# A change to a kernel

A Trainium2 kernel in raw Bass for eight cores. Each change is traced through the code before it is run; then its result is given, and at the end why.

## The inputs

From the reference program:

~~~python
D_MODEL = 1024
BATCH = 32
SEQ = 256
DEPTH = 1
DEC_BATCH = 8
DEC_SEQ = 4096
PAST_LEN = 512
GRID_W = 64
D_RNN = 1024
RNN_HEADS = 16
RNN_HEAD_DIM = D_RNN // RNN_HEADS
CONV_W = 4
CONV_LEFT = 2
LRU_C = 8.0
D_GMLP = 1024
GMLP_GROUPS = 8
GMLP_GROUP_DIM = D_GMLP // GMLP_GROUPS
CHUNK = 128
D_FF = 2816
N_MOD = 9
EPS = 1e-6
IN_COLS = 2 * D_RNN + 2 * D_GMLP + 2 * D_MODEL
IN_SPLITS = (D_RNN, 2 * D_RNN, 2 * D_RNN + D_GMLP, 2 * D_RNN + 2 * D_GMLP,
             2 * D_RNN + 2 * D_GMLP + D_MODEL)
kernel_name = "hybrid_rglru_gmlp_diffusion_step"
def setup_inputs(seed: int = 0) -> dict:
    key = jax.random.key(seed)
    ks = jax.random.split(key, 40)
    nrm = lambda k, shape, s: jax.random.normal(k, shape, jnp.float32) * s
    gain = lambda k, shape: 1.0 + 0.02 * jax.random.normal(k, shape, jnp.float32)
    L = DEPTH
    a0 = jax.random.uniform(ks[18], (L, 2, D_RNN), jnp.float32, 0.9, 0.999)
    return {
        "x_prompt": nrm(ks[0], (BATCH, SEQ, D_MODEL), 1.0),
        "x_sample": nrm(ks[1], (DEC_BATCH, DEC_SEQ, D_MODEL), 1.0),
        "state_rnn_fwd": nrm(ks[2], (DEC_BATCH, DEPTH, D_RNN), 1.0),
        "state_rnn_bwd": nrm(ks[3], (DEC_BATCH, DEPTH, D_RNN), 1.0),
        "c": nrm(ks[4], (DEC_BATCH, D_MODEL), 1.0),
        "c_ctx": nrm(ks[5], (D_MODEL,), 1.0),
        "w_mod": nrm(ks[6], (L, D_MODEL, N_MOD * D_MODEL), D_MODEL ** -0.5),
        "b_mod": nrm(ks[7], (L, N_MOD * D_MODEL), 0.02),
        "norm1": gain(ks[8], (L, D_MODEL)),
        "norm2": gain(ks[9], (L, D_MODEL)),
        "norm3": gain(ks[10], (L, D_MODEL)),
        "ff1_gate": nrm(ks[11], (L, D_MODEL, D_FF), D_MODEL ** -0.5),
        "ff1_up": nrm(ks[12], (L, D_MODEL, D_FF), D_MODEL ** -0.5),
        "ff1_down": nrm(ks[13], (L, D_FF, D_MODEL), D_FF ** -0.5),
        "w_in": nrm(ks[14], (L, D_MODEL, IN_COLS), D_MODEL ** -0.5),
        "conv_w": nrm(ks[15], (L, CONV_W, D_RNN), CONV_W ** -0.5),
        "conv_b": nrm(ks[16], (L, D_RNN), 0.02),
        "w_r": nrm(ks[17], (L, 2, RNN_HEADS, RNN_HEAD_DIM, RNN_HEAD_DIM), RNN_HEAD_DIM ** -0.5),
        "b_r": nrm(ks[19], (L, 2, D_RNN), 0.02),
        "w_i": nrm(ks[20], (L, 2, RNN_HEADS, RNN_HEAD_DIM, RNN_HEAD_DIM), RNN_HEAD_DIM ** -0.5),
        "b_i": nrm(ks[21], (L, 2, D_RNN), 0.02),
        "lam": jnp.log(a0 / (1.0 - a0)),
        "gmlp_norm": gain(ks[22], (L, D_GMLP)),
        "w_s": nrm(ks[23], (L, GMLP_GROUPS, CHUNK, CHUNK), CHUNK ** -0.5),
        "b_s": gain(ks[24], (L, GMLP_GROUPS, CHUNK)),
        "w_br": nrm(ks[25], (L, D_RNN, D_MODEL), D_RNN ** -0.5),
        "w_bg": nrm(ks[26], (L, D_GMLP, D_MODEL), D_GMLP ** -0.5),
        "w_out": nrm(ks[27], (L, D_MODEL, D_MODEL), D_MODEL ** -0.5),
        "ff2_gate": nrm(ks[28], (L, D_MODEL, D_FF), D_MODEL ** -0.5),
        "ff2_up": nrm(ks[29], (L, D_MODEL, D_FF), D_MODEL ** -0.5),
        "ff2_down": nrm(ks[30], (L, D_FF, D_MODEL), D_FF ** -0.5),
        "norm_f": gain(ks[31], (D_MODEL,)),
    }
~~~

## The kernel

This version passes the check below. Parts that the changes do not touch are left out, as marked.

~~~python
import contextlib
import math
import numpy as np
import concourse.bass as bass
import concourse.mybir as mybir
from concourse.bass_utils import run_bass_kernel_spmd
F32 = mybir.dt.float32
BF16 = mybir.dt.bfloat16
I32 = mybir.dt.int32
AF = mybir.ActivationFunctionType
ALU = mybir.AluOpType
D = 1024
DFF = 2816
NJ = DFF // 128
NT = 10
EPS = 1e-6
# ... lines 17 to 22 stand in the diff
    def __init__(self, vb, f):
        self.vb = vb
        self.f = f
    def get(self):
        return self.f(self.vb.b)
class VB:
# ... lines 29 to 33 left out
def res(x):
    return x.get() if isinstance(x, Lazy) else x
class Prog:
    ENG = ("pe", "act", "dve", "pool", "sp")
    def __init__(self):
        self.ops = []
# ... lines 40 to 43 left out
        self.first = False
        self.groups = {}
    def add(self, eng, emit, reads=(), writes=(), dma=False, dur=0.1, tbl=None, cost=0.0, vbs=()):
        i = len(self.ops)
        deps = set()
        lw = self.last_w
        rd = self.readers
        for k in reads:
            j = lw.get(k)
            if j is not None:
                deps.add(j)
        for k in writes:
            j = lw.get(k)
            if j is not None:
                deps.add(j)
            r = rd.get(k)
            if r:
                deps.update(r)
        deps.discard(i)
        for k in reads:
            r = rd.get(k)
            if r is None:
                r = rd[k] = []
            r.append(i)
        for k in writes:
            lw[k] = i
            rd[k] = []
        for v in vbs:
            v.left += 1
        g = self.grp if eng == "act" and tbl is not None else None
        if g is not None:
            n = self.groups.setdefault(g, [0, 0])
            n[1] += 1
            if self.first:
# ... lines 78 to 84 stand in the diff
        left = [0] * n
        for i, op in enumerate(ops):
            left[i] = len(op["deps"])
            for d in op["deps"]:
                succ[d].append(i)
        ready = {e: [] for e in self.ENG}
        rt = [0.0] * n
# ... lines 92 to 103 left out
        def at(e, i):
# ... lines 105 to 122 left out
        while len(order) < n:
# ... lines 124 to 141 left out
            t0, e = best
# ... lines 143 to 161 left out
            dur = op["dur"]
# ... lines 163 to 176 left out
            end = t0 + dur
            free[e] = end
            if op["dma"]:
                st = max(end, dma_free)
                dma_free = st + op["cost"]
                end = dma_free + dma_lat
            for v in op["vbs"]:
                v.left -= 1
                v.users.append(i)
                if v.left == 0:
                    banks.append((end + lat, v.b, v))
            order.append(i)
# ... lines 189 to 196 stand in the diff
            newpos[i] = p
        out = []
        for i in order:
            op = ops[i]
            op["deps"] = {newpos[d] for d in op["deps"]}
            out.append(op)
        self.ops = out
        self.end = max(free.values())
    def build(self, nc, stack, dma_ring):
        ops = self.ops
# ... lines 207 to 221 left out
        for i, op in enumerate(ops):
# ... lines 223 to 225 left out
            for d in sorted(op["deps"], reverse=True):
# ... lines 227 to 237 left out
                waits.append(d)
# ... lines 239 to 266 left out
        def run(engname, eng):
            for i, op in enumerate(ops):
                if op["eng"] != engname:
                    continue
                for d in op["waits"]:
                    sem, val, _ = ops[d]["sig"]
                    eng.wait_ge(sem, val)
# ... lines 274 to 277 left out
            if engname in dsem:
                n = n_dma[engname]
                K = dma_ring[engname]
                for j in range(min(n, K)):
                    last_n = ((n - 1 - j) // K) * K + j
                    eng.wait_ge(dsem[engname][j], 16 * (last_n // K + 1))
# ... lines 284 to 298 left out
def build_nc():
    nc = bass.Bass("TRN2", target_bir_lowering=False)
    P = Prog()
    def din(name, shape):
        return nc.dram_tensor(name, list(shape), F32, kind="ExternalInput").ap()
    def dout(name, shape):
        return nc.dram_tensor(name, list(shape), F32, kind="ExternalOutput").ap()
    def dscr(name, shape, dt):
        return nc.dram_tensor(name, list(shape), dt, kind="Internal").ap()
    xin = din("xin", [NT, 128, 4096])
    vecs = din("vecs", [128, 256])
    gvb_d = din("gvb", [128, D])
    bs_d = din("bs", [1, D])
# ... lines 312 to 316 left out
    PIECES = {"mod": (18, 4096), "gu1": (11, 4096), "wd1": (8, 2816), "wx": (2, 4096), "wg": (2, 4096),
              "wv": (2, 4096), "wu": (2, 4096), "f1": (4, 4096), "f2": (4, 4096), "wo": (2, 4096),
              "gu2": (11, 4096), "wd2": (8, 2816)}
    WSRC = {k: din("w_" + k, [n, 128, m]) for k, (n, m) in PIECES.items()}
    WSCR = {k: dscr("s_" + k, [n, 128, m], BF16) for k, (n, m) in PIECES.items() if k != "mod"}
# ... lines 322 to 328 left out
    with contextlib.ExitStack() as top:
        INFO = {}
        cur = [16640]
        def al(name, shape, dt, at=None):
            n = int(np.prod(shape[1:])) * (2 if dt == BF16 else 4)
            off = cur[0] if at is None else at
            if at is None:
                cur[0] += (n + GR - 1) // GR * GR
            h = nc.alloc_sbuf_tensor_at(name, list(shape), dt, offset=off)
            INFO[h[:].name] = (off, 2 if dt == BF16 else 4)
            return h
        PS = top.enter_context(nc.psum_tensor("PS", [128, 8, 512], F32))
        psname = PS[:].name
        def keys(ap):
            if isinstance(ap, Lazy):
                return [("vb", ap.vb.i)]
            st = ap.ap
            row = st[0][0]
            lo = hi = ap.offset % row
            for step, n in st[1:]:
                d = step * (n - 1)
                if d < 0:
                    lo += d
                else:
                    hi += d
            base, sz = INFO[ap.name]
            return range((base + lo * sz) // GR, (base + hi * sz + sz - 1) // GR + 1)
        def ks(*aps):
            out = []
            for a in aps:
                if a is not None and not isinstance(a, (int, float)):
                    out.extend(keys(a))
            return out
        def vbs(*aps):
            return tuple({a.vb.i: a.vb for a in aps if isinstance(a, Lazy)}.values())
        def cols(ap):
            ap = ap.f(0) if isinstance(ap, Lazy) else ap
            n = 1
            for _, m in ap.ap[1:]:
                n *= m
            return n
# ... lines 370 to 373 left out
        def bank(v):
            return Lazy(v, lambda b: PS[:, b, :])
        def bankc(v, lo, hi):
            return Lazy(v, lambda b: PS[:, b, lo:hi])
        def mm(out, pairs, rd, start=True, stop=True, claim=(), before=None):
            def emit(e):
                n = len(pairs)
                ins = None
                o = res(out)
                for i, (l, rh) in enumerate(pairs):
                    ins = e.matmul(o, lhsT=l, rhs=rh, start=(start and i == 0), stop=(stop and i == n - 1))
                return ins
            P.add("pe", emit, ks(*rd) + ([("vo", before.i)] if before else []), ks(out, *claim) + [("vo", out.vb.i)], dur=len(pairs) * max(0.064, 0.000421 * cols(out)), vbs=vbs(out))
        TSET = {AF.Silu: 1, AF.Tanh: 3, AF.Gelu_apprx_tanh: 2, AF.Exp: 4, AF.Ln: 4, AF.Square: 7, AF.Copy: 7, AF.Identity: 7,
                AF.Sigmoid: 8, AF.Sin: 1}
        def act(out, in_, func, bias=None, scale=None, accum=None, claim=()):
            def emit(e):
                kw = {}
                if bias is not None:
                    kw["bias"] = bias
                if scale is not None:
                    kw["scale"] = scale
                if accum is not None:
                    kw["accum_out"] = accum
                return e.activation(out=out, in_=res(in_), func=func, **kw)
            P.add("act", emit, ks(in_, bias, scale), ks(out, accum, *claim), dur=0.17 + 0.00085 * cols(out) + (0.1 if bias is not None else 0.0),
                  tbl=TSET[func], vbs=vbs(in_))
        def tt(eng, out, in0, in1, op):
            P.add(eng, lambda e: e.tensor_tensor(out=out, in0=res(in0), in1=res(in1), op=op), ks(in0, in1), ks(out),
# ... lines 403 to 413 stand in the diff
        def cp(eng, out, in_):
            P.add(eng, lambda e: e.tensor_copy(out=out, in_=in_), ks(in_), ks(out), dur=0.12 + 0.0005 * cols(out))
        def memset(eng, ap, val):
            P.add(eng, lambda e: e.memset(ap, val), (), ks(ap), dur=0.1 + 0.0005 * cols(ap))
        ISSUE = {"sp": 0.08, "act": 0.08, "pool": 0.9}
        def dcost(ap, scale):
            sz = 2 if ap.dtype == BF16 else 4
            n = 1
            for _, m in ap.ap:
                n *= m
            return n * sz * scale / DMABW
        def ld(eng, out, in_, r=(), cast=False):
            P.add(eng, lambda e: e.dma_start(out=out, in_=in_), list(r), ks(out), dma=True, dur=ISSUE[eng],
                  cost=dcost(out, 2.6 if cast else 1.0))
        def st(eng, out, in_, w=()):
            P.add(eng, lambda e: e.dma_start(out=out, in_=in_), ks(in_), list(w), dma=True, dur=ISSUE[eng], cost=dcost(in_, 1.0))
        XG = [al("XG%d" % i, [128, 8, 512], F32) for i in range(2)]
        XM = al("XM", [128, 8, 512], BF16)
        HM = al("HM", [128, 8, 512], BF16)
        YG = al("YG", [128, 8, 512], BF16)
        ZB = al("ZB", [128, 8, 512], BF16)
        SQ = al("SQ", [128, 8, 512], BF16)
        NW = 4
        WR = [al("WR%d" % i, [128, 4096], BF16) for i in range(NW)]
        off = lambda t: INFO[t[:].name][0]
        hoff = [cur[0], cur[0] + NJ * 1024]
# ... lines 440 to 443 left out
        soff = cur[0]
        cur[0] = soff + 25344
        class Pool:
            def __init__(self, tag, spec):
                self.r = {}
                for nm, (n, cols, dt, at) in spec.items():
                    sz = cols * (2 if dt == BF16 else 4)
                    self.r[nm] = [al("%s%s%d" % (tag, nm, i), [128, cols], dt, at=at + sz * i) for i in range(n)]
                self.i = {nm: 0 for nm in spec}
            def get(self, nm):
                i = self.i[nm]
                self.i[nm] = i + 1
                return self.r[nm][i % len(self.r[nm])]
# ... lines 457 to 475 stand in the diff
        NTMP = 4
        TMP = [al("TMP%d" % i, [128, 512], F32) for i in range(NTMP)]
        BD = al("BD", [128, 2, 2, 8, 128], BF16)
        GVB = al("GVB", [128, D], F32)
        WST = al("WST", [128, 8, 128], BF16)
# ... lines 481 to 499 left out
        XRC = al("XRC", [128, 8, 4], F32)
# ... lines 501 to 503 left out
        SB2 = al("SB2", [128, 8, 2], BF16)
# ... lines 505 to 507 left out
            tcnt[0] += 1
            return t
        def cond(t):
            return 0 if t < 8 else 1
        def sh_ap(c_, k, m):
            return MOD[:, c_, 3 * k * 8 + m:3 * k * 8 + m + 1]
# ... lines 514 to 525 stand in the diff
                ld("sp", slot[:, 0:n], WSCR[kind][idx], [("W", kind, idx)])
# ... lines 527 to 536 stand in the diff
                        for kc in range(8):
                            ins = e.matmul(PS[:, b.b, (4 * h + m) * 2:(4 * h + m) * 2 + 2],
# ... lines 539 to 545 stand in the diff
                k = i // 3
                if i % 3 == 1:
                    stt(NS[:, c_, k, :], MOD[:, c_, 8 * i:8 * i + 8], 1.0, VT[:, R_N1 + 8 * k:R_N1 + 8 * k + 8], ALU.add, ALU.mult)
                elif i % 3 == 2:
                    ts("dve", GH[:, c_, k, :], MOD[:, c_, 8 * i:8 * i + 8], 0.5, None, ALU.mult)
        def norm_sq(xg, hh):
            act(SQ[:, 4 * hh:4 * hh + 4, :], xg[:, 4 * hh:4 * hh + 4, :], AF.Square)
        def norm_mm():
            b = nb()
            mm(bank(b), [(ONES[:], SQ[:, m, :]) for m in range(8)], [SQ[:], ONES[:]])
# ... lines 556 to 573 left out
        def ff_gu(which, tiles, first):
            hold = {}
            def step(j):
# ... lines 577 to 580 left out
                for (xm, h) in tiles:
# ... lines 582 to 584 left out
                    sg = temp()
                    for (b, a) in ((bg, 0), (bu, 1)):
                        mm(bank(b), [(wv[:, a, kc, jj * 128:(jj + 1) * 128], xm[:, kc, :]) for kc in range(8)], [w[:], xm[:]],
                           claim=(sg[:],) if a == 0 else (), before=bg if a == 1 else None)
# ... lines 589 to 610 left out
        def wx_keys(i):
            return [("W", "wx", i, q) for q in range(4)]
        def wx_slice(pl, c, first):
            sl = pl.get("WX")
            i, q = c // 4, c % 4
            src = slice(q * 1024, (q + 1) * 1024)
            if first:
                ld("pool", sl[:], WSRC["wx"][i][:, src], cast=True)
                st("sp", WSCR["wx"][i][:, src], sl[:], [("W", "wx", i, q)])
            else:
                ld("sp", sl[:], WSCR["wx"][i][:, src], [("W", "wx", i, q)])
# ... lines 622 to 654 stand in the diff
            xc, xcb = xcv
            dc = 8 * d + c
            th = pl.get("TH")
            ti = pl.get("TI")
            spans = [(0, 512)] + ([(512, 513)] if W > 512 else [])
            for lo, hi in spans:
                for kind, dst, hb in ((0, th, HBR), (1, ti, HBI)):
                    b = nb()
                    mm(bankc(b, 0, hi - lo), [(BD[:, d, kind, c, :], xcb[:, s0 + lo:s0 + hi])],
                       [BD[:, d, kind, c, :], xcb[:, s0 + lo:s0 + hi]])
                    act(dst[:, lo:hi], bankc(b, 0, hi - lo), AF.Tanh, bias=hb[:, dc:dc + 1], scale=0.5)
            jobs[(p, c, d)] = dict(th=th, ti=ti, W=W, xc=xc[:, s0:s0 + W], dc=dc)
        def ix(j):
            W = j["W"]
            stt(j["ti"][:, 0:W], j["ti"][:, 0:W], 1.0, j["xc"], ALU.add, ALU.mult)
        def ex1(pl, j, g):
            W, dc = j["W"], j["dc"]
            A = j["th"][:, 0:W]
            j["bb"] = pl.get("BB")
            P.grp, P.first = g, True
            act(A, A, AF.Exp, bias=L4[:, dc:dc + 1], scale=L4[:, dc:dc + 1], claim=(j["bb"][:, 0:W],))
            P.grp, P.first = None, False
            j["g"] = g
            stt(j["bb"][:, 0:W], A, 0.99999994, A, ALU.min, ALU.mult)
        def ex2(j):
            B = j["bb"][:, 0:j["W"]]
# ... lines 681 to 683 left out
        def ex3(j):
            B = j["bb"][:, 0:j["W"]]
# ... lines 686 to 688 left out
        def bx(j):
            W = j["W"]
# ... lines 691 to 694 left out
        def scan_f(p, c, j):
            bb, A, W, h = j["bb"], j["th"], j["W"], j["ti"]
# ... lines 697 to 707 left out
        def scan_b(p, c, j):
            bb, A, h = j["bb"], j["th"], j["ti"]
# ... lines 710 to 719 left out
        def yr(c, jb, hf, g):
            bb = jb["ti"][:, 0:512]
            tt("dve", bb, bb, hf, ALU.add)
            tt("dve", g[:, c, :], g[:, c, :], bb, ALU.mult)
        clock = [0.0]
        def weave(main, sides):
# ... lines 726 to 728 left out
            t0 = clock[0]
# ... lines 730 to 743 left out
        tk8 = lambda t: t[:].rearrange("p a b -> p (a b)")
        def ld_x(t, xg):
            ld("sp", tk8(xg), xin[t])
# ... lines 747 to 773 left out
        def gr_steps(Ts, first):
            held = {}
            def step(T, c):
# ... lines 777 to 781 left out
                hm = T["hm"]
# ... lines 783 to 785 left out
        def v_steps(Ts, first):
            held = {}
            def step(T, n):
                if "w" not in held:
                    held["w"] = [piece("wv", 0, first), piece("wv", 1, first)]
                hm, vn = T["hm"], T["vn"]
# ... lines 792 to 808 left out
        def u_steps(Ts, first):
# ... lines 810 to 812 left out
            def um(T, g):
# ... lines 814 to 819 left out
                hm = T["hm"]
# ... lines 821 to 823 left out
            def mix(T, g):
                b = nb()
                vn = T["vn"]
                def emit(e):
# ... lines 828 to 844 left out
        def f_steps(loop, Ts, first):
            held = {}
            kind = "f1" if loop == 1 else "f2"
            def step(T, f):
# ... lines 849 to 851 left out
                hm, m2 = T["hm"], T["m2"]
# ... lines 853 to 858 left out
                src = T["yg"] if loop == 1 else T["gg"]
# ... lines 860 to 868 left out
        def out_steps(Ts, first):
            held = {}
            def step(T, m):
                if m % 4 == 0 and m not in held:
                    held[m] = held[m + 1] = held[m + 2] = held[m + 3] = piece("wo", m // 4, first)
                w = held[m]
                xg = T["xg"]
                o = (m % 4) * 1024
                b = nb()
                mg = T["yg"]
                mm(bank(b), [(w[:, o + kc * 128:o + (kc + 1) * 128], mg[:, kc, :]) for kc in range(8)], [w[:], mg[:]])
                stt(xg[:, m, :], bank(b), GH[:, cond(T["t"]), 1, m:m + 1], xg[:, m, :], ALU.mult, ALU.add)
# ... lines 881 to 887 stand in the diff
        memset("dve", LNH[:], math.log(0.5))
        memset("dve", EPSC[:], EPS)
        for c_ in range(2):
            act(SB2[:, :, c_], VT[:, 8 * c_:8 * c_ + 8], AF.Silu)
        sg_ = TMP[0][:, 0:16]
        act(sg_, VT[:, R_LAM:R_LAM + 16], AF.Sigmoid)
        act(LL[:], sg_, AF.Ln)
# ... lines 895 to 916 stand in the diff
        P.add("pool", lambda e: e.iota(RI[:], [[1, 64]], base=0, channel_multiplier=0), (), ks(RI[:]))
        cp("dve", QF, QI[:])
        cp("dve", RV, RI[:])
        act(FR, QF, AF.Exp, scale=-math.log(10000.0) / 256.0)
        for q2 in range(2):
            ts("dve", ANG[:, q2, :], RV, FR[:, q2:q2 + 1], None, ALU.mult)
        ts("dve", ANG[:, 2:4, :], ANG[:, 0:2, :], math.pi / 2, None, ALU.add)
        ts("dve", TQ, ANG, 1.0 / (2 * math.pi), 0.5, ALU.mult, ALU.add)
        cp("dve", KI[:], TQ)
        cp("dve", KF, KI[:])
        tt("dve", CM, KF, TQ, ALU.is_gt)
        tt("dve", KF, KF, CM, ALU.subtract)
        stt(ANG, KF, -2 * math.pi, ANG, ALU.mult, ALU.add)
        ts("dve", ANG, ANG, 3.14159, -3.14159, ALU.min, ALU.max)
        act(TAB[:], ANG, AF.Sin)
        for m in range(8):
            norm_apply(8, XG[0], 0, RS[0], XM, m)
# ... lines 934 to 939 stand in the diff
            lob = al("BSLO", [1, D], BF16, at=INFO[lo[:].name][0])
            tt("dve", lob[:], GVB[0:1, :], hi, ALU.subtract)
            st("sp", BSHS[0:1, :], hi, ["BSHS0"])
            st("sp", BSHS[1:2, :], lob[:], ["BSHS1"])
        def consts():
            ld("sp", BSH[:].rearrange("o g p -> o (g p)"), BSHS[:, :], ["BSHS0", "BSHS1"])
            ld("sp", GVB[:], gvb_d[:, :])
            ld("pool", WST[:].rearrange("p g q -> p (g q)"), wst_d[:, :])
            for d in range(2):
                ld("pool", BD[:, d].rearrange("p a c n -> p (a c n)"), bd_d[d])
# ... lines 950 to 956 stand in the diff
        sides.append((150, lambda: st("sp", XM3[2], tk8(ZB), [("XM3", 2)])))
        sides.append((205, lambda: norm_sq(XG[0], 0)))
        weave(ff_gu(1, [(XM, H[0]), (YG, H[1])], True) + ff_d(1, [(8, XG[0], H[0]), (9, XG[1], H[1])], True), sides)
        norm_sq(XG[0], 1)
        norm_rs(norm_mm(), RS[0])
        for m in range(8):
            norm_apply(8, XG[0], 1, RS[0], HM, m)
        st_xa("sp", 8, XG[0])
# ... lines 965 to 1002 stand in the diff
            norm_rs(norm_mm(), RS[1])
# ... lines 1004 to 1018 stand in the diff
        ld_xa(8, XG[1])
        main = f_steps(2, Ts, True) + out_steps(Ts, True)
        sides = [(56.5, lambda: ld_xa(9, XG[0])), (56.6, lambda: ld("sp", tk8(XM), XM3[2], [("XM3", 2)]))]
        sides += [(72, lambda: st("pool", XB[0], tk8(XG[1]), [("XB", 0)]))]
        weave(main, sides)
        def n1_sides(t, xg, tl):
            r = [(tl, lambda: ld_x(t, xg))]
            for m in range(8):
                r.append((50 + 1.4 * m, lambda m=m: pos_add(t, xg, m)))
            r += norm_sides(t, 0, xg, RS[0], XM, 62, 66, 70, 77, 2.2)
            return r
        for A in range(8):
            xg = XG[A % 2]
            xo = XG[1 - A % 2]
            p = A - 1
            main = ff_gu(1, [(XM, H[0])], False) + ff_d(1, [(A, xg, H[0])], False)
# ... lines 1035 to 1041 stand in the diff
                sides = norm_sides(p, 1, xo, RS[1], HM, None, 0.1, 5, 6, 1.4)
                sides += [(0.2, lambda p=p, xo=xo: st_xa("pool", p, xo)), (18, lambda p=p: st_hm(p, HM))]
                held = {}
                def fconv(p, c, held):
                    if c % 4 == 0:
                        slot = held["w"] = WR[wcnt[0] % NW]
                        wcnt[0] += 1
                        ld("sp", slot[:], WSCR["wx"][c // 4], wx_keys(c // 4))
                    conv(PF, p, c, HM, held["w"], (c % 4) * 1024, J)
                    a, n, s0 = win(p)
                    st("pool", XCS[c][:, a:a + n], J[(p, c)][0][:, s0:s0 + n], [("XC", c, p)])
                def fscan(p, c):
# ... lines 1054 to 1057 left out
                    st("pool", HFS[c][:, a:a + n], j["ti"][:, s0:s0 + n], [("HF", c, p)])
                def fe1(p, c):
                    j = J[(p, c, 0)]
                    ex1(PF, j, (p, GF(p, c), 0 if (p, c, 1) not in J else 1))
                    ex2(j)
                    ex3(j)
                for c in range(8):
                    t0 = 19 + 5.6 * c
                    sides += [(t0, lambda p=p, c=c, held=held: fconv(p, c, held)),
# ... lines 1067 to 1072 stand in the diff
                sides += [(30, lambda: ld("sp", tk8(YG), XM3[1], [("XM3", 1)])), (60, lambda: ld("sp", tk8(XG[0]), XB[0], [("XB", 0)])),
                          (77, lambda: ld("sp", tk8(XM), XM3[0], [("XM3", 0)]))]
            sides.append((100, lambda xg=xg: norm_sq(xg, 0)))
            weave(main, sides)
        T7 = TC(7, 0, HM, YG, ZB, XG[0])
        T6 = TC(6, 0, HM, YG, ZB, XG[1])
        Ts = {t: TC(t, 0, HM, YG, ZB, XG[(7 - t) % 2]) for t in range(8)}
        T7, T6 = Ts[7], Ts[6]
        main = (ff_gu(2, [(XM, H[0]), (YG, H[1])], True) + ff_d(2, [(8, XG[0], H[0]), (9, XG[1], H[1])], True)
                + v_steps([T7], False) + u_steps([T7], False) + f_steps(1, [T7], False) + f_steps(2, [T7], False)
                + out_steps([T7], False) + v_steps([T6], False) + u_steps([T6], False) + gr_steps([T6], False))
        sides = norm_sides(7, 1, XG[1], RS[1], HM, None, 0.1, 7, 8, 1.4)
# ... lines 1085 to 1110 left out
        for c in range(8):
            t0 = 36 + 22 * c
# ... lines 1113 to 1123 left out
        def b_ldxc(p, c):
            xc = PF.get("XC")
# ... lines 1126 to 1137 left out
        def b_gate(p, c):
            xc, xcb = J[(p, c)]
# ... lines 1140 to 1151 left out
        for A in range(7, -1, -1):
# ... lines 1153 to 1155 left out
            if A >= 1:
                B = A - 1
                T = Ts[B]
                main += f_steps(1, [T], False) + f_steps(2, [T], False) + out_steps([T], False)
                for c in range(8):
                    t0 = 6 + 8.3 * c
                    sides += [(t0 - 10, lambda B=B, c=c: b_ldxc(B, c)), (t0, lambda B=B, c=c: b_gate(B, c)),
                              (t0 + 7.5, lambda B=B, c=c: ix(J[(B, c, 1)])),
                              (74 + 4.5 * c, lambda B=B, c=c: b_ldhf(B, c)),
                              (77 + 4.5 * c, lambda B=B, c=c: b_e1(B, c)), (82.5 + 4.5 * c, lambda B=B, c=c: b_scan(B, c))]
                sides.append((40, lambda B=B, T=T: ld_xa(B, T["xg"])))
                sides += norm_sides(B, 2, T["xg"], RS[1], XM, 178, 186, 190, 193, 2.2)
                if A >= 2:
                    C = A - 2
# ... lines 1170 to 1176 stand in the diff
    f = lambda a: np.ascontiguousarray(np.asarray(a, dtype=np.float32))
    x_prompt, x_sample = f(inputs["x_prompt"]), f(inputs["x_sample"])
    c, c_ctx = f(inputs["c"]), f(inputs["c_ctx"])
    sf, sbw = f(inputs["state_rnn_fwd"]), f(inputs["state_rnn_bwd"])
    g = lambda n: f(inputs[n])[0]
    def kn(w):
# ... lines 1183 to 1218 left out
    for kind, nm in enumerate(("w_r", "w_i")):
# ... lines 1220 to 1250 left out
def kernel(**inputs):
    maps = make_in_maps(inputs)
    nc = build_nc()
    res = run_bass_kernel_spmd(nc, maps, core_ids=list(range(8)))
# ... lines 1255 to 1266 left out
~~~

## The check

Each version is built for the chip and then run in the instruction-level simulator with its race detector on. The run must end, and the outputs must be finite and agree with the reference within bounds. A version can fail by a data race, a semaphore race, a deadlock, NaN or inf, wrong values, a read of memory that it has not written, or a refusal by the build. The simulator fills memory that was never written with NaN and refuses most reads of bytes that still belong to an earlier tile.

## Change 1, to the kernel above

~~~diff
--- before.py
+++ after.py
@@ -17,6 +17,7 @@
 GR = 32
 DMABW = 270000.0
 SWITCH_BIAS = 6.0
+PE_LAT = 1.0
 R_C0, R_C1, R_BMOD, R_N1, R_N2, R_N3, R_NF = 0, 8, 16, 88, 96, 104, 112
 R_CW, R_CB, R_BR, R_BI, R_LAM, R_SF, R_SB = 128, 160, 168, 184, 200, 216, 224
 class Lazy:
@@ -78,7 +79,7 @@
                 n[0] += 1
         self.ops.append(dict(eng=eng, emit=emit, dma=dma, deps=deps, dur=dur, tbl=tbl, cost=cost, vbs=vbs, t=self.now, i=i,
                              grp=g, first=g is not None and self.first))
-    def schedule(self, nbanks, lat, dma_lat, switch, bias):
+    def schedule(self, nbanks, lat, pe_lat, dma_lat, switch, bias):
         ops = self.ops
         n = len(ops)
         succ = [[] for _ in range(n)]
@@ -189,8 +190,9 @@
             op["sim"] = (t0, end)
             for j in succ[i]:
                 left[j] -= 1
-                if rt[j] < end + lat:
-                    rt[j] = end + lat
+                w = end + (pe_lat if ops[j]["eng"] == "pe" and op["eng"] != "pe" else lat)
+                if rt[j] < w:
+                    rt[j] = w
                 if left[j] == 0:
                     unlock(j)
         for p, i in enumerate(order):
@@ -403,11 +405,11 @@
                   dur=0.15 + 0.00104 * cols(out), vbs=vbs(in0, in1))
         def ts(eng, out, in0, s1, s2, op0, op1=None):
             if op1 is None:
-                P.add(eng, lambda e: e.tensor_scalar(out=out, in0=in0, scalar1=s1, scalar2=None, op0=op0), ks(in0, s1), ks(out),
-                      dur=0.15 + 0.0008 * cols(out))
+                P.add(eng, lambda e: e.tensor_scalar(out=out, in0=res(in0), scalar1=s1, scalar2=None, op0=op0), ks(in0, s1), ks(out),
+                      dur=0.15 + 0.0008 * cols(out), vbs=vbs(in0))
             else:
-                P.add(eng, lambda e: e.tensor_scalar(out=out, in0=in0, scalar1=s1, scalar2=s2, op0=op0, op1=op1),
-                      ks(in0, s1, s2), ks(out), dur=0.15 + 0.0008 * cols(out))
+                P.add(eng, lambda e: e.tensor_scalar(out=out, in0=res(in0), scalar1=s1, scalar2=s2, op0=op0, op1=op1),
+                      ks(in0, s1, s2), ks(out), dur=0.15 + 0.0008 * cols(out), vbs=vbs(in0))
         def stt(out, in0, scalar, in1, op0, op1):
             P.add("dve", lambda e: e.scalar_tensor_tensor(out=out, in0=res(in0), scalar=scalar, in1=res(in1), op0=op0, op1=op1),
                   ks(in0, scalar, in1), ks(out), dur=0.18 + 0.0011 * cols(out), vbs=vbs(in0, in1))
@@ -457,19 +459,17 @@
         o = hoff[1]
         PF = Pool("F", {"TH": (8, 520, F32, o), "TI": (8, 520, F32, o + 16640), "BB": (3, 520, F32, o + 33280),
                         "XC": (3, 520, F32, o + 39520), "XCB": (2, 528, BF16, o + 45760), "HF": (3, 512, F32, o + 39520)})
-        PF.r["XR"] = PF.r["BB"]
-        PF.i["XR"] = 0
         assert o + 47872 <= cur[0]
         sq = off(SQ)
         PD = Pool("D", {"TH": (4, 520, F32, soff), "TI": (4, 520, F32, soff + 8320), "BB": (3, 520, F32, soff + 16640),
                         "XC": (2, 520, F32, sq), "XCB": (2, 528, BF16, sq + 4160), "WX": (1, 1024, BF16, soff + 22912)})
-        PD.r["XR"] = PD.r["BB"]
-        PD.i["XR"] = 0
         x0, x1 = off(XG[0]), off(XG[1])
         PC = Pool("C", {"TH": (4, 520, F32, soff), "TI": (4, 520, F32, soff + 8320), "BB": (4, 520, F32, soff + 16640),
-                        "XC": (4, 520, F32, x1), "XCB": (4, 528, BF16, x1 + 8320), "XR": (2, 520, F32, x0 + 8192),
-                        "WX": (1, 1024, BF16, x1 + 12544)})
-        PC.r["WX"].append(al("CWX1", [128, 1024], BF16, at=x0 + 12416))
+                        "XC": (3, 520, F32, x0 + 8192), "XCB": (1, 528, BF16, x0 + 14432), "WX": (3, 1024, BF16, hoff[1] + 16384)})
+        PC.r["XC"].append(al("CXC3", [128, 520], F32, at=hoff[0] + 16384))
+        PC.r["WX"].append(al("CWX3", [128, 1024], BF16, at=hoff[0] + 18464))
+        PC.r["XCB"].append(al("CXCB1", [128, 528], BF16, at=hoff[0] + 20512))
+        PC.r["XCB"] += [al("CXCB%d" % (2 + i), [128, 528], BF16, at=x1 + 1056 * i) for i in range(2)]
         G9 = al("G9", [128, 8, 512], BF16, at=x0)
         XGT = al("XGT", [128, 8, 512], F32, at=soff)
         RS = [al("RS%d" % i, [128, 512], F32) for i in range(2)]
@@ -514,12 +514,14 @@
         def vt(r):
             return VT[:, r:r + 1]
         wcnt = [0]
+        gate_first = []
         def piece(kind, idx, first=False):
             slot = WR[wcnt[0] % NW]
             wcnt[0] += 1
             n = PIECES[kind][1]
             if first:
-                ld("pool", slot[:, 0:n], WSRC[kind][idx], cast=True)
+                r = keys(gate_first[0][:]) if gate_first and wcnt[0] <= NW else ()
+                ld("pool", slot[:, 0:n], WSRC[kind][idx], r, cast=True)
                 if kind != "mod":
                     st("sp", WSCR[kind][idx], slot[:, 0:n], [("W", kind, idx)])
             else:
@@ -527,10 +529,23 @@
             return slot
         def precast(kind, idx):
             P.add("pool", lambda e: e.dma_start(out=WSCR[kind][idx], in_=WSRC[kind][idx]), [], [("W", kind, idx)], dma=True)
-        def mod_group(i):
+        def mod_group(i, slots=None, stage=None):
             b = nb()
             for h in range(2):
-                w = piece("mod", 2 * i + h, True)
+                if slots is None:
+                    w = piece("mod", 2 * i + h, True)
+                else:
+                    w = slots[h]
+                    if stage is None:
+                        ld("pool", w[:], WSRC["mod"][2 * i + h], cast=True)
+                    else:
+                        ld("sp", stage[h][:], WSRC["mod"][2 * i + h])
+                        for q in range(2):
+                            z = slice(2048 * q, 2048 * q + 2048)
+                            if q == 0:
+                                cp("dve", w[:, z], stage[h][:, z])
+                            else:
+                                act(w[:, z], stage[h][:, z], AF.Copy)
                 def emit(e, w=w, h=h):
                     ins = None
                     for m in range(4):
@@ -539,7 +554,7 @@
                                            lhsT=w[:, kc * 512 + m * 128:kc * 512 + (m + 1) * 128], rhs=SB2[:, kc, :],
                                            start=(kc == 0), stop=(kc == 7))
                     return ins
-                P.add("pe", emit, ks(w[:], SB2[:]), ks(bank(b)), dur=2.1, vbs=(b,))
+                P.add("pe", emit, ks(w[:], SB2[:]), ks(bank(b)), dur=1.1, vbs=(b,))
             for c_ in range(2):
                 pv = Lazy(b, lambda q, c_=c_: PS[:, q, 0:16].rearrange("p (r c) -> p r c", c=2)[:, :, c_])
                 tt("dve", MOD[:, c_, 8 * i:8 * i + 8], pv, VT[:, R_BMOD + 8 * i:R_BMOD + 8 * i + 8], ALU.add)
@@ -622,33 +637,31 @@
             return sl, 0
         def conv(pl, p, c, hm, w, o, jobs):
             b = nb()
-            mm(bank(b), [(w[:, o + kc * 128:o + (kc + 1) * 128], hm[:, kc, :]) for kc in range(8)], [w[:, o:o + 1024], hm[:]])
-            xr = pl.get("XR")
             xc = pl.get("XC")
             xcb = pl.get("XCB")
+            mm(bank(b), [(w[:, o + kc * 128:o + (kc + 1) * 128], hm[:, kc, :]) for kc in range(8)], [w[:, o:o + 1024], hm[:]],
+               claim=(xc[:, 0:512],))
             W = width(p)
+            tap = lambda k: vt(R_CW + 8 * k + c)
             if p < 8:
-                if p == 0:
-                    memset("dve", xr[:, 0:3], 0.0)
-                else:
-                    cp("dve", xr[:, 0:3], XRC[:, c, 0:3])
-                act(xr[:, 3:515], bank(b), AF.Copy)
+                act(xc[:, 0:512], bank(b), AF.Identity, bias=vt(R_CB + c), scale=tap(3))
+                if p == 7:
+                    ts("dve", xc[:, 512:513], bankc(b, 511, 512), tap(2), vt(R_CB + c), ALU.mult, ALU.add)
+                for k in (2, 1, 0):
+                    n0 = 3 - k
+                    stt(xc[:, n0:512], bankc(b, 0, 512 - n0), tap(k), xc[:, n0:512], ALU.mult, ALU.add)
+                    if p == 7 and k < 2:
+                        stt(xc[:, 512:513], bankc(b, 510 + k - 1, 510 + k), tap(k), xc[:, 512:513], ALU.mult, ALU.add)
+                    if p > 0:
+                        stt(xc[:, 0:n0], XRC[:, c, k:3], tap(k), xc[:, 0:n0], ALU.mult, ALU.add)
                 if p < 7:
                     act(XRC[:, c, 0:3], bankc(b, 509, 512), AF.Copy)
-                else:
-                    memset("dve", xr[:, 515:516], 0.0)
-                src = [xr[:, k:k + W] for k in range(4)]
-                dst = xc[:, 0:W]
             else:
-                x3 = xr[:, 0:518].rearrange("p (s l) -> p s l", l=259)
-                memset("dve", x3[:, :, 0:2], 0.0)
-                memset("dve", x3[:, :, 258:259], 0.0)
-                act(x3[:, :, 2:258], Lazy(b, lambda q: PS[:, q, :].rearrange("p (s l) -> p s l", l=256)), AF.Copy)
-                src = [x3[:, :, k:k + 256] for k in range(4)]
-                dst = xc[:, 0:512].rearrange("p (s l) -> p s l", l=256)
-            ts("dve", dst, src[0], vt(R_CW + c), vt(R_CB + c), ALU.mult, ALU.add)
-            for k in range(1, 4):
-                stt(dst, src[k], vt(R_CW + 8 * k + c), dst, ALU.mult, ALU.add)
+                act(xc[:, 0:512], bank(b), AF.Identity, bias=vt(R_CB + c), scale=tap(2))
+                x3 = xc[:, 0:512].rearrange("p (s l) -> p s l", l=256)
+                for k, lo, hi in ((1, 1, 256), (0, 2, 256), (3, 0, 255)):
+                    stt(x3[:, :, lo:hi], Lazy(b, lambda q, k=k, lo=lo, hi=hi: PS[:, q, :].rearrange("p (s l) -> p s l", l=256)[:, :, lo + k - 2:hi + k - 2]),
+                        tap(k), x3[:, :, lo:hi], ALU.mult, ALU.add)
             act(xcb[:, 0:W], xc[:, 0:W], AF.Copy)
             jobs[(p, c)] = (xc, xcb)
         def gate(pl, p, c, d, xcv, jobs, s0=0, W=512):
@@ -881,7 +894,6 @@
             return [(1.75, lambda T=T, m=m: step(T, m)) for T in Ts for m in range(8)]
         ld("sp", VT[:], vecs[:, :])
         ld_x(8, XG[0])
-        ld("sp", GVB[0:1, :], bs_d[:, :])
         memset("dve", ONES[:], 1.0)
         memset("dve", NEGH[:], -0.5)
         memset("dve", ONEC[:], 1.0)
@@ -895,22 +907,26 @@
         ts("dve", L4[:], LL[:], 4.0, None, ALU.mult)
         ts("dve", HBR[:], VT[:, R_BR:R_BR + 16], 0.5, None, ALU.mult)
         ts("dve", HBI[:], VT[:, R_BI:R_BI + 16], 0.5, None, ALU.mult)
-        mod_group(0)
-        mod_group(1)
-        ld("pool", tk8(XG[1]), xin[9])
+        STG = [al("STG%d" % i, [128, 4096], F32, at=hoff[0] + 16384 * i) for i in range(4)]
+        MS = [al("MS%d" % i, [128, 4096], BF16, at=off(t)) for i, t in enumerate((XM, YG, HM, ZB))]
+        MS.append(al("MS4", [128, 4096], BF16, at=soff + 16384))
+        mod_group(0, MS[0:2], STG[0:2])
+        mod_group(1, MS[2:4], STG[2:4])
+        gate_first.append(STG[3])
+        ld_x(9, XG[1])
         for i in range(2):
             norm_sq(XG[i], 0)
             norm_sq(XG[i], 1)
             norm_rs(norm_mm(), RS[i])
-        QI = al("QI", [128, 2], I32, at=hoff[0])
-        SCR = al("SCR", [128, 2048], F32, at=hoff[0] + 4096)
+        QI = al("QI", [128, 2], I32, at=off(WST))
+        SCR = al("SCR", [128, 1280], F32, at=off(BD))
         QF = SCR[:, 0:2]
         FR = SCR[:, 32:34]
-        RI = al("RI", [128, 64], I32, at=hoff[0] + 128)
+        RI = al("RI", [128, 64], I32, at=off(WST) + 128)
         RV = SCR[:, 64:128]
         ANG = SCR[:, 256:512].rearrange("p (a b) -> p a b", b=64)
         TQ = SCR[:, 512:768].rearrange("p (a b) -> p a b", b=64)
-        KI = al("KI", [128, 4, 64], I32, at=hoff[0] + 1024)
+        KI = al("KI", [128, 4, 64], I32, at=off(WST) + 512)
         KF = SCR[:, 768:1024].rearrange("p (a b) -> p a b", b=64)
         CM = SCR[:, 1024:1280].rearrange("p (a b) -> p a b", b=64)
         P.add("pool", lambda e: e.iota(QI[:], [[128, 2]], base=0, channel_multiplier=1), (), ks(QI[:]))
@@ -934,6 +950,7 @@
         for m in range(8):
             norm_apply(9, XG[1], 0, RS[1], YG, m)
         def bsh():
+            ld("sp", GVB[0:1, :], bs_d[:, :])
             hi = BSH[0:1, :, :].rearrange("o g p -> o (g p)")
             cp("dve", hi, GVB[0:1, :])
             lo = TMP[0]
@@ -950,7 +967,7 @@
         T8 = TC(8, 0, HM, YG, ZB, XG[1])
         T9 = TC(9, 1, XM, SQ, G9, XG[0])
         sides = [(20, bsh), (60, lambda: ld_x(0, XGT)), (150, consts),
-                 (62, lambda: mod_group(2)), (120, lambda: mod_group(3)), (165, lambda: mod_group(4))]
+                 (45, lambda: mod_group(2, MS[2:5:2])), (100, lambda: mod_group(3, MS[2:5:2])), (150, lambda: mod_group(4, MS[2:5:2]))]
         for m in range(8):
             sides.append((90 + 2 * m, lambda m=m: pos_add(0, XGT, m)))
         sides += norm_sides(0, 0, XGT, RS[0], ZB, 108, 112, 118, 122, 3)
@@ -965,38 +982,47 @@
         J = {}
         def GF(p, c):
             return c // 2
-        def c_front(c):
-            w, o = wx_slice(PC, c, True)
-            for T in (T8, T9):
+        WXH = {}
+        def c_front(k):
+            T = (T8, T9)[k % 2]
+            for c in (2 * (k // 2), 2 * (k // 2) + 1):
+                if k % 2 == 0:
+                    WXH[c] = wx_slice(PC, c, True)
+                w, o = WXH[c]
                 conv(PC, T["t"], c, T["hm"], w, o, J)
-        def c_gates(c):
+        def kk(k):
+            return 8 + k % 2, (2 * (k // 2), 2 * (k // 2) + 1)
+        def c_gates(k):
+            t, cs = kk(k)
             for d in range(2):
-                for T in (T8, T9):
-                    gate(PC, T["t"], c, d, J[(T["t"], c)], J)
-        def jobs(c):
-            return [J[(t, c, d)] for d in range(2) for t in (8, 9)]
-        def c_ix(c):
-            for j in jobs(c):
+                for c in cs:
+                    gate(PC, t, c, d, J[(t, c)], J)
+        def jobs(k):
+            t, cs = kk(k)
+            return [J[(t, c, d)] for d in range(2) for c in cs]
+        def c_ix(k):
+            for j in jobs(k):
                 ix(j)
-        def c_e1(c):
-            for j in jobs(c):
-                ex1(PC, j, ("C", c))
-        def c_e2(c):
-            for j in jobs(c):
+        def c_e1(k):
+            for j in jobs(k):
+                ex1(PC, j, ("C", k))
+        def c_e2(k):
+            for j in jobs(k):
                 ex2(j)
-            for j in jobs(c):
+            for j in jobs(k):
                 ex3(j)
-        def c_scan(c):
-            for j in jobs(c):
+        def c_scan(k):
+            t, cs = kk(k)
+            for j in jobs(k):
                 bx(j)
-            for t in (8, 9):
+            for c in cs:
                 scan_f(t, c, J[(t, c, 0)])
-            for t in (8, 9):
+            for c in cs:
                 scan_b(t, c, J[(t, c, 1)])
-        def c_yr(c):
-            for T in (T8, T9):
-                t = T["t"]
-                yr(c, J[(t, c, 1)], J[(t, c, 0)]["ti"][:, 0:512], T["gg"])
+        def c_yr(k):
+            t, cs = kk(k)
+            for c in cs:
+                yr(c, J[(t, c, 1)], J[(t, c, 0)]["ti"][:, 0:512], (T8, T9)[k % 2]["gg"])
         def n9():
             norm_sq(XG[1], 0)
             norm_sq(XG[1], 1)
@@ -1004,15 +1030,15 @@
             for m in range(8):
                 norm_apply(9, XG[1], 1, RS[1], XM, m)
             st_xa("sp", 9, XG[1])
-        sides = [(0, n9), (15, lambda: c_front(0)), (26, lambda: c_gates(0)), (30, lambda: c_ix(0))]
+        sides = [(2, n9), (1, lambda: c_front(0)), (9, lambda: c_gates(0)), (13, lambda: c_ix(0))]
         for c in range(8):
-            t0 = 34 + 22 * c
+            t0 = 17 + 22 * c
             sides += [(t0, lambda c=c: c_e1(c)), (t0 + 3.5, lambda c=c: c_e2(c)), (t0 + 9, lambda c=c: c_scan(c)),
                       (t0 + 12, lambda c=c: c_yr(c))]
             if c < 7:
                 sides += [(t0 + 3, lambda c=c: c_front(c + 1)), (t0 + 13, lambda c=c: c_gates(c + 1)),
                           (t0 + 18, lambda c=c: c_ix(c + 1))]
-        sides += [(100, lambda: mod_group(5)), (165, lambda: mod_group(6)), (215, lambda: mod_group(7))]
+        sides += [(100, lambda: mod_group(5)), (150, lambda: mod_group(6)), (180, lambda: mod_group(7))]
         Ts = [T8, T9]
         main = gr_steps(Ts, True) + v_steps(Ts, True) + u_steps(Ts, True) + f_steps(1, Ts, True)
         weave(main, sides)
@@ -1035,7 +1061,7 @@
             if A == 0:
                 sides = norm_sides(8, 2, XG[1], RS[0], HM, 0.1, 0.2, 4, 6, 1.2) + norm_sides(9, 2, XG[0], RS[1], ZB, 4.1, 4.2, 8, 16, 1.2)
                 sides += [(17, lambda: st("pool", XM3[0], tk8(HM), [("XM3", 0)])), (26, lambda: st("pool", XM3[1], tk8(ZB), [("XM3", 1)])), (0.1, lambda: st("pool", XB[1], tk8(XG[0]), [("XB", 1)])),
-                          (28, lambda: ld_x(0, XG[0])), (30, lambda: mod_group(8))]
+                          (28, lambda: ld_x(0, XG[0]))]
                 for m in range(8):
                     sides.append((40 + 1.2 * m, lambda m=m: pos_add(0, XG[0], m)))
             else:
@@ -1067,6 +1093,8 @@
                               (t0 + 7.9, lambda p=p, c=c: gate(PF, p, c, 0, J[(p, c)], J)),
                               (t0 + 12.9, lambda p=p, c=c: ix(J[(p, c, 0)])),
                               (77 + 4.5 * c, lambda p=p, c=c: fe1(p, c)), (82.5 + 4.5 * c, lambda p=p, c=c: fscan(p, c))]
+            if A == 3:
+                sides.append((40, lambda: mod_group(8)))
             if A < 7:
                 sides += n1_sides(A + 1, xo, 30)
             else:
@@ -1170,7 +1198,7 @@
                     sides.append((170.5, lambda C=C: ld_hm(C)))
                     main += v_steps([Ts[C]], False) + u_steps([Ts[C]], False) + gr_steps([Ts[C]], False)
             weave(main, sides)
-        P.schedule(8, 0.1, 2.0, 1.3, SWITCH_BIAS)
+        P.schedule(8, 0.1, PE_LAT, 2.0, 1.3, SWITCH_BIAS)
         P.build(nc, top, {"sp": 16, "act": 4, "pool": 16, "pe": 1, "dve": 1})
     return nc
 def make_in_maps(inputs):
~~~

### Trace

1. The diff, in order.
- `PE_LAT` and `schedule(..., pe_lat, ...)`: a modelled delay in `rt[j]` only.
- `ts`: a lazy PSUM `in0`, with `vbs`.
- Pools: XR removed from PF, PD and PC. PC gets XC ×4, XCB ×4 and WX ×4 at new addresses.
- `gate_first`: the first NW `piece(..., first)` loads also read STG[3]'s keys.
- `mod_group(slots, stage)`: MS slots, and F32 staging cast by DVE and ACT.
- `conv`: accumulates from the PSUM bank into `xc` and claims `xc`.
- Prologue: STG and MS are new; QI, RI, KI and SCR move; the bias load moves into `bsh`.
- C phase: step k is one tile with two channel chunks; `n9` goes to 2; mod groups are retimed; group 8 moves to A == 3.

2. Does `pe_lat` break an order? It only raises `rt[j]`. `left[j]` still counts every dependency, and deps are renumbered through `newpos`. Closed.

3. Conv, p < 8. The old form was xc[j] = Σ tap_k·xr[j+k], with xr[3:515] the bank, so the source is bank[j+k-3]. New: ACT gives tap 3 on j = 0..511 with the bias. k=2 gives n0=1 and bank[0:511] onto xc[1:512]; k=1 gives bank[0:510] onto xc[2:512]; k=0 gives bank[0:509] onto xc[3:512]. All match. The head adds XRC[k:3], length 3-k, to xc[0:n0]; old xr[j+k] for j < 3-k covers indices k..2. At p=0 the head was zero and is skipped. XRC is rewritten from bank columns 509..511 after those reads, and the key on XRC orders it.

4. Conv, p=7, column 512. Old: xr[512..514] are bank 509, 510, 511, and xr[515] is zero. New: `ts` takes bank 511 with tap 2 and the bias; k=1 takes `bankc(510, 511)`; k=0 takes `bankc(509, 510)`. Equal, and written before `act(xcb[:, 0:W], ...)` reads it.

5. Conv, tiles 8 and 9. The centre is tap 2. k=1 puts 0..254 on 1..255, k=0 puts 0..253 on 2..255, and k=3 puts 1..255 on 0..254, per 256-long sequence. The old zero borders at 0:2 and 258 give the same sums.

6. Operand rules. Each `stt` has at most one PSUM tensor (`in0`) and SBUF `in1`; the Trainium skill allows a VectorE instruction one PSUM tensor input, and pointer scalars do not count. The tap and bias of `ts` are both F32 columns of VT. ACTIVATE takes a [128,1] scale and bias. Legal.

7. Can two engines touch the bank unordered? Matmul to readers is ordered by the vb key. The main ACT read precedes the `stt` reads through `xc`. At p=0, however, the XRC copy on ACT has no earlier XRC reader and may overlap the DVE `stt` reads. At p=7, `ts` writes byte 2048 of xc, a different 32-byte granule from ACT's bytes 0..2047, so those two reads are also unordered. Both pairs are read against read, with no write that could change bytes. The Trainium skill says even such reads raise PSUM_COLLISION on silicon. Whether this simulator reports it cannot be read from the code: a residual risk, since a race detector over accesses normally needs a write.

8. Bank release: `vbs` counts every Lazy user, the new `ts` included. The claim of xc[0:512] makes the matmul wait for xc's old readers before taking a bank. Column 512 is unclaimed, but its last readers are the same wide instructions that read the claimed part. No hold-and-wait follows.

9. PC addresses. XC 0..2: x0+8192..14432; XCB0 to 15488, under 16384, above G9's 8192. WX 0..2: hoff[1]+16384..22528, exactly NJ·1024. On hoff[0]: XC3 16384..18464, WX3 to 20512, XCB1 to 21568, under 22528. XCB2 and XCB3: x1..x1+2112. `al` registers every address in INFO, so keys order overlaps. Where T's `vn` and `m2` lie is left out; the chosen 16384 offset cannot be checked against them.

10. Does x1 clobber XG[1] before `n9`? k=0 at time 1 takes XCB0 and XCB1. k=1 at 17+3=20 takes XCB2 and XCB3, after `n9` at 2. Among the fronts, XM for tile 9 is also needed first at k=1. The main `gr_steps` could read XM before 2 if tiles alternate inside; its loop is left out, while `out_steps` prints tile-major. Not followed further.

11. Rotation. Front k+1 at t0+3 takes the other two XC/XCB. Front k+2 comes a period later, after `c_ix(k)` and the gates of k. WX: k=0 loads slots 0,1, used again by k=1; k=2 loads 2,3; k=4 returns to 0,1. TH and TI: four jobs per k; gates k+1 at t0+13 follow `c_yr` at t0+12. BB has four.

12. Prologue. STG spans hoff[0]..+65536. MS0..3 lie on XM, YG, HM and ZB, whose normal writes come later. SCR is 5120 bytes in BD's 8192; KI ends at 1536 in WST's 2048; both are loaded by `consts` at 150. `bsh` loads GVB row 0 before copying it. Staged loads are F32 to F32 on sp, so no DMA cast. `gate_first` adds a read of an already emitted load: no cycle.

13. Mod groups 2..4 use HM and MS4, soff+16384..24576 within 25344, above XGT's 16384 bytes. HM's first norm write follows the weave. Group 4 at 150 precedes `norm_apply(8, XG[0], 1, ...)`.

14. Group 8 is i=8: GH k=2, needed only by `ff_d(2, ...)` after the A loop. At A=3, time 40, it takes two WR slots. The c=0 wx slot had its last conv at 19+16.8=35.8; the next is loaded at 41.4. Two slots remain for the gu1 piece in use. Holds.

15. The arithmetic and the lifetimes agree with the old ones. The riskiest new accesses are conv's direct PSUM reads by ACT and DVE; values are held by the vb key and by the `xc` chain, leaving only read-read overlap. A pass is forecast, with a PSUM bank conflict as the next possibility.

Verdict before the run: it passes the check (chance of passing: 77 in 100).

### Result

The version failed with a data race.

~~~text
PsumBankConflict: PSUM bank conflict (core 0): DVE READ(PS) and the earlier Activation READ(PS) both use PSUM bank 3, partitions 0-31, and nothing orders them: the earlier instruction is Activation instruction #480 and engine DVE is only synchronized with Activation instructions through #479.
Prior Instruction I-21119 : ACT Activation out=[dt.float32@XRC_161_set:[[32, 128], [1, 3]]] in=[dt.float32@PS_set+2045:[[4096, 128], [1, 3]], 0, 1, 0] func=ActivationFunctionType.Copy 
Current Instruction I-26154 : DVE TensorScalarPtr out=[dt.float32@FXC0_83_set+1:[[520, 128], [1, 511]]] in=[dt.float32@PS_set+1536:[[4096, 128], [1, 511]], dt.float32@VT_143_set+144:[[256, 128], [1, 1]], dt.float32@FXC0_83_set+1:[[520, 128], [1, 511]]] op0=AluOpType.mult reverse0=False op1=AluOpType.add reverse1=False apply_transpose=False is_tensor_scalar_addr=False is_scalar_tensor_tensor=True is_tensor_tensor_scan=False negate_second_output=False  update:S[s_dve]++1
~~~

## Trying a fix

Step 7 found it: at p=0 the XRC copy on ACT (#480, bank 3, columns 509..511) has no order against the `stt` with tap column 144, so k=2, c=0, which DVE issues later. Its second pair, `ts` at p=7 against the main ACT read, needs ordering too.

~~~diff
--- before.py
+++ after.py
@@ -641,9 +641,9 @@
             xcb = pl.get("XCB")
             mm(bank(b), [(w[:, o + kc * 128:o + (kc + 1) * 128], hm[:, kc, :]) for kc in range(8)], [w[:, o:o + 1024], hm[:]],
-               claim=(xc[:, 0:512],))
+               claim=(xc[:, 0:513],))
             W = width(p)
             tap = lambda k: vt(R_CW + 8 * k + c)
             if p < 8:
-                act(xc[:, 0:512], bank(b), AF.Identity, bias=vt(R_CB + c), scale=tap(3))
+                act(xc[:, 0:512], bank(b), AF.Identity, bias=vt(R_CB + c), scale=tap(3), claim=(xc[:, 512:513],))
                 if p == 7:
                     ts("dve", xc[:, 512:513], bankc(b, 511, 512), tap(2), vt(R_CB + c), ALU.mult, ALU.add)
@@ -656,5 +656,5 @@
                         stt(xc[:, 0:n0], XRC[:, c, k:3], tap(k), xc[:, 0:n0], ALU.mult, ALU.add)
                 if p < 7:
-                    act(XRC[:, c, 0:3], bankc(b, 509, 512), AF.Copy)
+                    act(XRC[:, c, 0:3], bankc(b, 509, 512), AF.Copy, claim=(xc[:, 511:512],))
             else:
                 act(xc[:, 0:512], bank(b), AF.Identity, bias=vt(R_CB + c), scale=tap(2))
~~~

The XRC copy now follows the k=0 `stt`, the last DVE read of the bank for p < 7. At p=7 `ts` follows the main ACT read through column 512, which the matmul also claims before it takes a bank. The claims only point backward and touch no bytes outside the 520-column slot. A fault in the moved buffers or the retimed C phase could still have been hidden, as this run stopped at the first conflict. Chance of passing: 82 in 100.

The patched version passed the check.

The pass confirms that the reported conflict is gone and that no fault hidden behind it fails the check; the patched version was not run on a chip. The patch cures the fault: both pairs now have a dependency. It gives up only the freedom of those reads to overlap, and later readers of the end of `xc` also wait for the copy. No run tested the p=7 hunks alone. `add`, where a read takes `lw.get(k)` alone, is the general place to mend.

## Why change 1 failed

The case turns on `add`: its `for k in reads` loop gives a read the last writer as its dependency, never an earlier reader. Two reads of one bank by ACT and DVE are therefore ordered only if some other buffer ties them.

In the earlier kernel ACT made both bank reads, and DVE read `xr` in SBUF. The PSUM page of the Trainium skill says that ScalarE and VectorE reads of one bank and quadrant collide and mostly return wrong data, so results on a chip can be wrong when they overlap in time.

The trace in hindsight. Step 7 named this very pair, then let it go: "a race detector over accesses normally needs a write", and step 15 kept "only read-read overlap" as a leftover risk. That rule was assumed. The result reports the bank conflict as a data race, and step 7 itself recalled that such reads collide. Nothing at p=0 orders the copy against the `stt` reads of the bank, so the conflict could be forecast from the page.

Step 7's second pair, at p=7, is also unordered by the code. Its statement that the main ACT read precedes the `stt` reads through `xc` misses the k=1 and k=0 `stt` on column 512, whose `xc` key ties them only to the `ts`. No run reported that conflict, as the first one stopped the simulation. In the patched version the Identity claims that column, so the `ts` and both of these `stt` follow it. The recounts in steps 3, 4 and 5 hold.

To carry over. When a change lets a second engine read a PSUM bank directly, check that every pair of reads by two engines on the same bank and quadrant is ordered, since dependencies tracked only where one access is a write leave them free and they collide without any write.
